# A change to a kernel

A Trainium2 kernel in Tile. Each change is traced through the code before it is run; then its result is given, and at the end why.

## The inputs

From the reference program:

~~~python
D_MODEL = 2048
BATCH = 1
SEQ = 256
DEPTH = 1
N_HEADS_A = 16
D_LAT = 256
D_HEAD_A = 128
D_ATTN = N_HEADS_A * D_HEAD_A
N_HEADS_IDX = 16
D_IDX = 64
TOPK_MAX = 256
Q_BLOCK = 128
D_RNN = 2048
N_BLK_RNN = 16
D_BLK_RNN = D_RNN // N_BLK_RNN
CONV_W = 4
LRU_C = 8.0
N_BUCKETS = 32
MAX_DIST = 128
ALPHA = (2 * DEPTH) ** 0.25
BETA = (8 * DEPTH) ** -0.25
LN_EPS = 1e-5
IN_SIZES = (N_HEADS_A * D_LAT, D_LAT, D_ATTN, N_HEADS_IDX * D_IDX, D_IDX, N_HEADS_IDX,
            D_RNN, D_RNN, D_MODEL, D_MODEL)
D_IN = sum(IN_SIZES)
SPLIT_POINTS = tuple(int(v) for v in np.cumsum(IN_SIZES)[:-1])
kernel_name = "hybrid_dsa_rglru_gated_deepnorm"
_drawn_inputs = setup_inputs
def setup_inputs(seed: int = 0) -> dict:
    key = jax.random.key(seed)
    ks = jax.random.split(key, 18)
    f32 = jnp.float32
    nrm = lambda k, shape, s: jax.random.normal(k, shape, f32) * s
    u = jax.random.uniform(ks[9], (DEPTH, D_RNN), f32, 0.9, 0.999)
    p = u ** (1.0 / LRU_C)
    lru_lambda = jnp.log(p) - jnp.log1p(-p)
    return {
        "x": jax.random.normal(ks[0], (BATCH, SEQ, D_MODEL), f32),
        "w_in": nrm(ks[1], (DEPTH, D_MODEL, D_IN), D_MODEL ** -0.5),
        "kv_norm_g": 1.0 + nrm(ks[2], (DEPTH, D_LAT), 0.02),
        "w_uv": nrm(ks[3], (DEPTH, N_HEADS_A, D_LAT, D_HEAD_A), D_LAT ** -0.5),
        "w_branch_a": nrm(ks[4], (DEPTH, D_ATTN, D_MODEL), BETA * D_ATTN ** -0.5),
        "conv_w": nrm(ks[5], (DEPTH, CONV_W, D_RNN), CONV_W ** -0.5),
        "conv_b": nrm(ks[6], (DEPTH, D_RNN), 0.02),
        "w_gate_a": nrm(ks[7], (DEPTH, N_BLK_RNN, D_BLK_RNN, D_BLK_RNN), D_BLK_RNN ** -0.5),
        "b_gate_a": nrm(ks[8], (DEPTH, D_RNN), 0.02),
        "w_gate_x": nrm(ks[10], (DEPTH, N_BLK_RNN, D_BLK_RNN, D_BLK_RNN), D_BLK_RNN ** -0.5),
        "b_gate_x": nrm(ks[11], (DEPTH, D_RNN), 0.02),
        "lru_lambda": lru_lambda,
        "w_branch_b": nrm(ks[12], (DEPTH, D_RNN, D_MODEL), BETA * D_RNN ** -0.5),
        "rel_bias": nrm(ks[13], (N_BUCKETS, N_HEADS_A), 0.5),
        "w_out": nrm(ks[14], (DEPTH, D_MODEL, D_MODEL), BETA * D_MODEL ** -0.5),
        "ln_g": 1.0 + nrm(ks[15], (DEPTH, D_MODEL), 0.02),
        "ln_b": nrm(ks[16], (DEPTH, D_MODEL), 0.02),
    }
def setup_inputs(seed=0):
    import zlib
    import numpy as np
    out = dict(_drawn_inputs(seed))
    spreads = {}
    factors = {'kv_norm_g': 8.0,
     'conv_b': 59.504,
     'w_gate_a': 32.112,
     'b_gate_a': 64.0,
     'b_gate_x': 64.0,
     'lru_lambda': 29.464,
     'rel_bias': 6.067,
     'ln_g': 7.535,
     'ln_b': 7.967,
     'w_gate_x': 8.0}
    for name, (base, spread) in spreads.items():
        noise = np.random.default_rng([zlib.crc32(name.encode()), seed]).standard_normal(out[name].shape)
        drawn = base * np.exp(spread * noise) if base else spread * noise
        out[name] = __import__('jax').numpy.asarray(drawn.astype(out[name].dtype))
    for name, factor in factors.items():
        out[name] = (out[name] * factor).astype(out[name].dtype)
    return out
~~~

## The kernel

This version passes the check below. Parts that the changes do not touch are left out, as marked.

~~~python
import math
from contextlib import ExitStack
import numpy as np
import concourse.bass as bass
import concourse.tile as tile
from concourse import mybir
from concourse._compat import with_exitstack
from concourse.masks import make_identity
F32 = mybir.dt.float32
F32R = mybir.dt.float32r
AF = mybir.ActivationFunctionType
OP = mybir.AluOpType
PSUM = bass.MemoryType.PSUM
DRAM = bass.MemoryType.DRAM
P = 128
T = 256
DM = 2048
KT = DM // P
# ... lines 19 to 38 left out
A_Q = A_K + DI
NA = A_Q + 4 * P
VL = 512
HG = 4
SLAB = HG * VL
CHUNKS = ("ga", "ba", "gb", "bb")
def col_jobs():
    jobs = [("qi", i) for i in range(4, 8)]
    jobs += [("ag", i) for i in range(16)]
    jobs += [("q", i) for i in range(2 * NH)]
# ... lines 49 to 69 stand in the diff
    return steps[:1] if i == 3 else steps[i - 4:i - 3] if i > 4 else []
def ticks(job):
    return 16 if job[0] in CHUNKS else 4
class Rows:
    def __init__(self, parts):
        self.parts = parts
    def __getitem__(self, key):
        p, k, c = key
        if isinstance(k, slice):
            e = k.start // (KT // 2)
            return self.parts[e][p, k.start - e * (KT // 2):k.stop - e * (KT // 2), c]
        return self.parts[k // (KT // 2)][p, k % (KT // 2), c]
@with_exitstack
def layer(ctx, tc, ar, out):
    nc = tc.nc
    jobs = col_jobs()
    at, end = {}, 0
# ... lines 87 to 92 stand in the diff
    wpool = ctx.enter_context(pool("wpool"))
    big = ctx.enter_context(pool("big"))
    ev = ctx.enter_context(pool("ev"))
    psum = ctx.enter_context(tc.tile_pool(name="psum", bufs=1, space=PSUM))
    dram = ctx.enter_context(tc.tile_pool(name="dram", bufs=1, space=DRAM))
    ctx.enter_context(tc.manual_schedule())
    def f(ap):
        return ap.bitcast(F32)
    def hi_of(hi, src):
        nc.scalar.activation(hi, src, AF.Copy)
    def lo_of(lo, src, hi):
        nc.vector.tensor_sub(lo, src, f(hi))
    accs, auxs = [0, 1, 2, 3], [4, 5, 6, 7]
    def bank(n, name):
        return psum.tile([P, 512], F32, name=name, tag=f"bank{n}", bufs=1)
    def acc_tile(name):
        accs.append(accs.pop(0))
        return bank(accs[-1], name)
    def aux_tile(name):
        auxs.append(auxs.pop(0))
        return bank(auxs[-1], name)
# ... lines 114 to 121 left out
    def spawn(t, gen):
        agenda.setdefault(t, []).append(gen)
    def tick(t):
        for gen in agenda.pop(t, []):
            try:
                wait = next(gen)
            except StopIteration:
                continue
            spawn(t + (wait or 1), gen)
    zero = const.tile([P, P], mybir.dt.bfloat16, name="zero")
    nc.vector.memset(zero, 0.0)
    one = const.tile([P, 1], F32, name="one")
    nc.vector.memset(one, 1.0)
    nc.scalar.activation(one, one, AF.Copy)
    eps = const.tile([P, 1], F32, name="eps")
    nc.vector.memset(eps, EPS)
    ident = const.tile([P, P], F32, name="ident")
    make_identity(nc, ident)
    params = const.tile([P, 8, 16], F32, name="params")
    causal = const.tile([P, 2, T], F32, name="causal", tag="causal", bufs=1)
    mask = const.tile([P, 2, T], F32, name="mask")
    kvg = const.tile([P, DL], F32, name="kvg")
    relb = const.tile([P, P], F32, name="relb")
    c8 = const.tile([P, 16], F32, name="c8")
    nc8 = const.tile([P, 16], F32, name="nc8")
    xs = Rows([big.tile([P, KT // 2, 2 * T], F32R, name=f"xs{e}", tag=f"xs{e}", bufs=1) for e in range(2)])
    dv = dram.tile([NH, VL], F32, name="dv")
    dz = [dram.tile([P, HG, VL], F32, name=f"dz{g}") for g in range(NH // HG)]
    tiles = [job for job in jobs if job[0] not in CHUNKS]
    halves, where = [], {}
    for job in jobs:
        if job[0] == "q" and job[1] % 8 == 4:
            where["uv", job[1] // 8] = len(halves)
            halves.append(("wuv", job[1] // 8, 0))
        for pc in range(8 if job[0] in CHUNKS else 2):
            step = seven(job) and (seven(job)[0], seven(job)[1][pc])
            if step and step[1] is not None:
                where[step] = len(halves)
                halves += [(step[0] + e, step[1], 0) for e in "ab"]
            where[job, pc] = len(halves)
            halves.append(("w" + job[0], job[1], pc) if job[0] in CHUNKS else ("wt", tiles.index(job), pc))
        if job[0] == "q":
# ... lines 164 to 172 stand in the diff
    st = {"load": 0, "split": 0}
    def load_to(n):
        while st["load"] < min(n, len(halves)):
            i = st["load"]
            kind, a, s = halves[i]
            st["load"] += 1
            if kind in ("s1b", "s2b", "t1b") or kind in ("j2", "j4") and a % 2:
                continue
            if kind == "s1a":
                nc.sync.dma_start(form[a], ar["wgb"][0, 4 + a // 2, :, a % 2, :])
            if kind == "t1a":
                if a == 0:
                    t2.append(big.tile([P, KT // 2, 2 * T], F32, name="t2", tag="xs0", bufs=1))
                nc.sync.dma_start(t2[0][:, a, :], ar["wbb"][1, 4 + a // 2, :, a % 2, :])
            raw = wpool.tile([P, 1024], F32, name=f"raw{i}", tag="raw", bufs=4)
            raws[i] = raw
            if kind == "t2":
                nc.sync.dma_start(raw[:, :512], ar["wbb"][0, 4 + a // 2, :, a % 2, :])
                continue
            if kind == "wt":
                src = ar["wt"][a, :, s * 8:(s + 1) * 8, :].rearrange("p k c -> p (k c)")
            elif kind == "j1":
                src = ar["wj"][a].rearrange("p k c -> p (k c)")
            elif kind in ("j2", "j3", "j4"):
                src = {"j2": ar["wgb"][3, 4 + a // 2], "j3": ar["wga"][2, a], "j4": ar["wga"][2, 4 + a // 2]}[kind]
                src = src.rearrange("p k c -> p (k c)")
            elif kind in ("s1a", "s2a"):
                src = ar["ws"][a + (8 if kind == "s2a" else 0)].rearrange("p k c -> p (k c)")
            elif kind == "t1a":
                src = ar["wbp"][a].rearrange("p k c -> p (k c)")
            elif kind == "t3":
                src = ar["wbb"][1, 4 + a].rearrange("p k c -> p (k c)")
            else:
                src = ar[kind][a, s].rearrange("p k c -> p (k c)")
            nc.sync.dma_start(raw, src)
    form = {}
    t2 = []
    def sums(i):
        kind, k, _ = halves[i]
        if kind in ("j2", "j4") and k % 2:
            i = next(n for n in reversed(range(i)) if halves[n][:2] == (kind, k - 1))
# ... lines 214 to 226 left out
        if kind == "t2":
            return nc.vector.tensor_sub(raw[:, 512:], t2[0][:, k, :], raw[:, :512])
        nc.vector.tensor_sub(raw[:, 512:], raw[:, 512:], raw[:, :512])
        if kind == "t1a":
            return nc.vector.tensor_sub(t2[0][:, k, :], t2[0][:, k, :], raw[:, 512:])
        nc.vector.tensor_sub(form[k], form[k], raw[:, 512:])
    def split_to(n):
        while st["split"] < min(n, len(halves)):
            i = st["split"]
            kind, k, _ = halves[i]
            follower = halves[i + 1][0] if i + 1 < len(halves) else None
            if follower in ("s1a", "t1a"):
                load_to(i + 2)
                sums(i + 1)
            load_to(i + 1)
            if NZ <= i < NZ + 4:
                raw = raws.pop(i)
                pieces = []
                for e in range(2):
                    late = i == NZ + 3 and e == 1
                    hi, lo = slot(f"wh{i}_{e}", late=late), slot(f"wl{i}_{e}", late=late)
# ... lines 248 to 250 left out
                    pieces.append((hi, lo))
                parts[i] = pieces
            else:
                if kind in ("s1b", "t1b"):
                    raw = raws.pop(i - 1)
                    v2 = form[k] if kind == "s1b" else t2[0][:, k, :]
                    nc.vector.tensor_sub(raw[:, 512:], v2, raw[:, :512])
                    src = [(slice(0, 512), v2), (slice(512, 1024), raw[:, 512:])]
                elif kind == "j1":
                    src = [(slice(0, 512), raws.pop(i)[:, :512]), (slice(512, 1024), form[k])]
                elif kind in ("j2", "j4"):
                    n = i if k % 2 == 0 else next(n for n in reversed(range(i)) if halves[n][:2] == (kind, k - 1))
                    raw = raws.pop(n) if k % 2 else raws[n]
# ... lines 264 to 266 left out
                else:
                    raw = raws[i] if kind in ("s1a", "t1a") else raws.pop(i)
# ... lines 269 to 277 left out
                parts[i] = (hi, lo)
            if follower in ("j1", "j2", "j3", "j4", "t2"):
                load_to(i + 2)
                sums(i + 1)
            st["split"] += 1
# ... lines 283 to 285 left out
    def mm6(o, pairs):
        n = len(pairs)
        for i, ((sh, sl), (mh, ml)) in enumerate(pairs):
# ... lines 289 to 298 left out
    with pool("pha", side="right") as pha:
# ... lines 300 to 311 left out
        def split_a(k):
            xr, wr = ins[k]
            hi_of(xs[:, k, :T], xr)
            lo_of(xs[:, k, T:], xr, xs[:, k, :T])
# ... lines 316 to 387 left out
    def post_a():
# ... lines 389 to 391 left out
        tmp = idx.tile([P, 3, 2], F32, name="rt")
# ... lines 393 to 438 left out
    def scores(i):
# ... lines 440 to 447 left out
        for g in range(2):
            rl.append(idx.tile([P, 2 * T], F32, name=f"rl{i}_{g}", tag="rl", bufs=4))
# ... lines 450 to 515 left out
    def values(g):
        i = where["uv", g]
        split_to(i + 5)
        load_to(i + 9)
        hi, lo = parts.pop(i)
# ... lines 521 to 524 left out
        split_to(i + 6)
        load_to(i + 10)
        def post():
            hi = att.tile([P, 2, 4 * P], F32R, name=f"vh{g}", tag="vh", bufs=2)
            lo = att.tile([P, 2, 4 * P], F32R, name=f"vl{g}", tag="vl", bufs=2)
            for s in range(2):
                hi_of(hi[:, s, :], pss[s])
            yield
            for s in range(2):
                lo_of(lo[:, s, :], pss[s], hi[:, s, :])
            vs[g] = (hi, lo)
        return post()
    qs = {}
    def post_q(i, ps):
        h, d = divmod(i, 2)
        s = yield from evac(ps, f"q{i}")
# ... lines 541 to 546 left out
    us = {}
    def head(h):
        q = qs.pop(h)
# ... lines 550 to 556 left out
        bm = bias.pop(h)
# ... lines 558 to 601 left out
        s = yield from evac(ps, f"pv{h}")
        yield
        u = tmp_tile(f"ua{h}", "u", 2)
        nc.vector.tensor_mul(u, s, gates.pop(("ag", h))[:, h % 2 * T:(h % 2 + 1) * T])
        yield
        us[h] = slot(f"ua{h}", late=h > 13)
        hi_of(us[h][:, :T], u)
        yield
        lo_of(us[h][:, T:], u, us[h][:, :T])
    gates = {}
    def post_ag(i, ps):
# ... lines 613 to 615 left out
        s = yield from evac(ps, f"ag{i}")
# ... lines 617 to 620 left out
    def post_ga(i, pss):
        for t in range(2):
            g = gates["ga", i, t] = gate_tile(f"ga{i}_{t}")
            nc.scalar.activation(g, pss[t], AF.Sigmoid)
            yield
    def post_gb(i, pss):
        for t in range(2):
            g = gates["gb", i, t] = gate_tile(f"gb{i}_{t}", "form")
# ... lines 629 to 635 left out
    def gate_bb(i):
        for t in range(2):
            g = gates["gb", i, t]
            nc.scalar.activation(g, g, AF.Sigmoid)
            yield 2
    def merge(i, t, product):
        g = gates["gb", i, t]
        nc.vector.tensor_mul(g, g, product)
        nc.vector.tensor_add(g, g, gates.pop(("ga", i, t)))
    def turn(i, banks):
        gs = [gates.pop(("gb", i, t)) for t in range(2)]
        for e in range(2):
            ps = bank(banks[e], f"psm{i}_{e}").rearrange("p (d s) -> p d s", d=2)
            for d in range(2):
                for t in range(2):
                    c = slice((2 * e + d) * P, (2 * e + d + 1) * P)
                    nc.tensor.transpose(ps[:, d, t * P:(t + 1) * P], gs[t][:, c], ident)
            yield
            d = slice(4 * i + 2 * e, 4 * i + 2 * e + 2)
# ... lines 655 to 666 stand in the diff
        m, e, z, q = (t[:, i, :] for i in range(4))
        nc.vector.tensor_scalar(m, lam, -1.0, None, op0=OP.mult)
        yield
        nc.vector.tensor_tensor(e, m, lam, op=OP.min)
        yield
        nc.scalar.activation(e, e, AF.Exp)
        yield
        nc.vector.tensor_scalar(z, e, 2.0, None, op0=OP.add)
        yield
        nc.vector.reciprocal(z, z)
# ... lines 677 to 706 left out
    def post_xr(n, ps):
        xp = rp.tile([P, T + 3], F32, name=f"xp{n}", tag="xp", bufs=2)
        nc.gpsimd.memset(xp[:, 0:3], 0.0)
        yield from evac(ps, f"xr{n}", dst=xp[:, 3:])
# ... lines 711 to 754 left out
    def post_rg(n, ps):
        s = yield from evac(ps, f"rg{n}")
# ... lines 757 to 769 left out
        us[n] = slot(f"ub{n}", late=n > 13)
        hi_of(us[n][:, :T], u)
        yield
        lo_of(us[n][:, T:], u, us[n][:, :T])
# ... lines 774 to 777 left out
    def load_norm():
        for e, k in enumerate(("lng", "lnb")):
            nc.gpsimd.dma_start(gb[e], ar[k].to_broadcast([P, DM]))
            yield 10
    S = {}
    def load_quarters(n):
        x = [gate_tile(f"form{n}_{j}", "form") for j in range(8)]
        form.update(enumerate(x))
# ... lines 786 to 790 left out
    def four(x, j):
        first, second = (x[e].rearrange("p (k t) -> p k t", k=2) for e in (j, j + 4))
        return [v[:, :, c] for v in (first, second) for c in (slice(0, P), slice(P, T))]
    def rows2(t):
        return t.rearrange("p (k t) -> p k t", k=2)
    def quarter_sums():
        x = yield from load_quarters(1)
# ... lines 798 to 801 left out
        for j in range(4):
# ... lines 803 to 805 left out
            v = [rows2(tmp_tile(f"sum{j}_{i}", tag, bufs))
                 for i, (tag, bufs) in enumerate((("g", 2), ("g", 2), ("u", 2), ("r", 3)))]
# ... lines 808 to 819 left out
    SJ = {}
    def early_sums():
        x = yield from load_quarters(0)
        yield 8
        homes = {(s, j): slot(f"sj{s}_{j}").rearrange("p (k e t) -> p k e t", k=2, e=2)
                 for s, j in [(1, j) for j in range(4)] + [(s, j) for j in range(4) for s in (2, 4)]}
        for j in range(4):
            yield 2
            a11, a21, a12, a22 = four(x, j)
            v = {s: rows2(tmp_tile(f"sumj{j}_{s}", tag, 2)) for s, tag in ((1, "g"), (2, "g"), (4, "u"))}
# ... lines 830 to 840 left out
    def late_sum(j):
        d = rows2(tmp_tile(f"s3d_{j}", "s"))
        x = [f(xs[:, 2 * j:2 * j + 2, c:c + P]) for c in (0, P, T, T + P)]
# ... lines 844 to 847 left out
        if j % 2:
            spare = const.tile([P, 2, T], F32R, name=f"spare{j}", tag="causal", bufs=1)
            hi, lo = (spare[:, i, :] for i in range(2))
        else:
            hi, lo = (ev.tile([P, T], F32R, name=f"s3{i}_{j}", tag="g", bufs=2) for i in "hl")
# ... lines 853 to 860 left out
    def quarter_step(job, k):
        i = where[job, k]
        split_to(i + 5)
        load_to(i + 9)
        def a(row, t):
            return xs[:, row, t * P:(t + 1) * P], xs[:, row, T + t * P:T + (t + 1) * P]
        todo = {"j1": lambda: ((1, a(k, 0)), (5, SJ[1, k])),
                "j2": lambda: ((3, SJ[4, k]), (6, SJ[2, k])),
                "j3": lambda: ((7, SJ[3, 2 * k]), (7, SJ[3, 2 * k + 1])),
                "j4": lambda: ((2, a(8 + k, 0)), (4, a(8 + k, 1)))}[job]()
        if k == 0:
            for p in sorted({p for p, _ in todo}):
                psj[p] = bank(3 if p in (1, 2, 3) else 7, f"psj_{p}")
        for e, (p, (mh, ml)) in enumerate(todo):
            hi, lo = (v[:, e * 512:(e + 1) * 512] for v in parts[i])
            last = k == (3 if job == "j3" else 7) and (p != 7 or e == 1)
# ... lines 877 to 879 left out
        parts.pop(i)
        split_to(i + 6)
        load_to(i + 10)
# ... lines 883 to 887 left out
    def after_j2():
# ... lines 889 to 893 left out
        gates["gb", 3, 0] = gate_tile("gb3_0")
        nc.vector.tensor_add(gates["gb", 3, 0], psj[3], cq["c"])
    def after_j3():
        nc.vector.tensor_add(cq["b"], psj[7], cq["b"])
        yield
        gates["gb", 3, 1] = gate_tile("gb3_1")
        nc.vector.tensor_add(gates["gb", 3, 1], psj[7], cq["c"])
    def after_j4():
# ... lines 902 to 904 left out
        accs.insert(0, 3)
        auxs.append(7)
# ... lines 907 to 910 left out
    after = {"j1": after_j1, "j2": after_j2, "j3": after_j3, "j4": after_j4}
    ps7 = {}
    def seven_step(phase, k):
        i = where[phase, k]
        split_to(i + 5)
        load_to(i + 9)
        def a(row, t):
            return xs[:, row, t * P:(t + 1) * P], xs[:, row, T + t * P:T + (t + 1) * P]
        todo = {"s1": ((1, a(k, 0), i, 0), (5, S[1, k], i, 1), (6, S[2, k], i + 1, 0), (7, S[3, k], i + 1, 1)),
                "s2": ((2, a(8 + k, 0), i, 0), (3, S[4, k], i, 1), (4, a(8 + k, 1), i + 1, 0))}[phase]
        if k == 0:
            for p, *_ in todo:
                ps7[p] = aux_tile(f"ps7_{p}")
        for p, (mh, ml), n, e in todo:
            hi, lo = (v[:, e * 512:(e + 1) * 512] for v in parts[n])
            nc.tensor.matmul(ps7[p], mh, hi, start=k == 0, stop=False)
            nc.tensor.matmul(ps7[p], mh, lo, start=False, stop=False)
            nc.tensor.matmul(ps7[p], ml, hi, start=False, stop=k == 7)
            if e == 1:
                split_to(i + 6)
                load_to(i + 10)
        for n in (i, i + 1):
            parts.pop(n)
        split_to(i + 7)
        load_to(i + 11)
# ... lines 936 to 945 left out
    def after_s2():
# ... lines 947 to 949 left out
        for t in range(2):
            gates["gb", 0, t] = gate_tile(f"gb0_{t}", "form")
        yield
        nc.vector.tensor_add(gates["gb", 0, 0], ps7[3], u4)
        nc.scalar.activation(gates["gb", 0, 1], c22, AF.Copy)
        for t, v in enumerate((u1, u3)):
            g = gates["ga", 3, t] = gate_tile(f"ga3_{t}", "form")
            nc.scalar.activation(g, v, AF.Sigmoid)
    SB = {}
    psb = {}
    def branch_sums(g):
        a, b = slice(4 * g, 4 * g + 4), slice(8 + 4 * g, 12 + 4 * g)
        if g == 0:
            SB.update((i, sp.tile([P, 2, 8, P], F32R, name=f"sb{i}", tag="s", bufs=4)) for i in range(1, 5))
# ... lines 964 to 967 left out
        nc.vector.tensor_sub(x[2], x[1], x[2])
        nc.vector.tensor_sub(x[4], x[4], x[2])
        yield
        for i in SB:
            hi_of(SB[i][:, 0, a, :], x[i])
        yield 2
        for i in SB:
            lo_of(SB[i][:, 1, a, :], x[i], SB[i][:, 0, a, :])
            if i == 2:
# ... lines 977 to 989 stand in the diff
                    psb[p] = bank(n, f"psb_{p}")
        elif phase == "t2":
            todo = ((2, a(8 + k, 0), i, 0), (4, a(8 + k, 1), i, 1))
            if k == 0:
# ... lines 994 to 1000 stand in the diff
            first = k == 0 and (phase != "t3" or e == 0)
            last = k == (3 if phase == "t3" else 7) and (phase != "t3" or e == 1)
            nc.tensor.matmul(psb[p], mh, hi, start=first, stop=False)
            nc.tensor.matmul(psb[p], mh, lo, start=False, stop=False)
            nc.tensor.matmul(psb[p], ml, hi, start=False, stop=last)
            if phase == "t1" and n == 2:
                parts.pop(i + 1)
                split_to(i + 6)
                load_to(i + 10)
        parts.pop(i)
        if phase == "t1":
            split_to(i + 7)
            load_to(i + 11)
    def after_t1():
        nonlocal gb
        u = sp.tile([P, 4, 512], F32, name="ubranch", tag="s", bufs=4)
        gb = [sp.tile([P, DM], F32, name=f"gb{e}", tag="s", bufs=4) for e in range(2)]
        psb["u"] = [u[:, i, :] for i in range(4)]
        u1, u3, u4, c22 = psb["u"]
        nc.scalar.activation(u1, psb[1], AF.Copy)
        nc.vector.tensor_add(u4, psb[6], u1)
        nc.vector.tensor_add(u3, psb[7], u4)
        nc.vector.tensor_add(c22, psb[5], u3)
        nc.vector.tensor_add(u4, psb[5], u4)
        yield
        yield from load_norm()
    def after_t2():
        u1, u3, u4, c22 = psb["u"]
        xs.parts[0] = big.tile([P, KT // 2, 2 * T], F32R, name="m0", tag="xs0", bufs=1)
        nc.vector.tensor_add(u1, psb[2], u1)
        merge(0, 0, u1)
        nc.vector.tensor_sub(u3, u3, psb[4])
        yield
        merge(0, 1, u3)
# ... lines 1035 to 1049 stand in the diff
        spawn(D0 + t, late_sum(j))
    spawn(at["ga", 0] + 2, quarter_sums())
    spawn(0, post_a())
    for i in range(4):
        spawn(1 + i, post_qi(i, psq[i]))
    spawn(25, rel())
    spawn(D0 + 118, lru_consts())
    for i in range(8):
        spawn(12 + 8 * (i // 2) + 2 * (i % 2), scores(i))
    spawn(13 + 4 * 7 + 6, top_keys())
    for h in range(NH):
        spawn(D0 + 8 * h + 9, load_bias(h))
        spawn(D0 + 8 * h + 18, head(h))
    for q in range(4):
        spawn(C0 + 4 if q == 0 else C0 + 16 * q - 3, load_wg(q))
    for n in range(16):
        spawn(G0 + 14 + 4 * n // 3, decay(n))
# ... lines 1067 to 1075 stand in the diff
        hi, lo = w[i] if isinstance(w, list) else (p[:, i * 512:(i + 1) * 512] for p in w)
        mh = xd[:, t * P:(t + 1) * P]
        ml = xd[:, T + t * P:T + (t + 1) * P]
        nc.tensor.matmul(o, mh, hi, start=d == first, stop=False)
        nc.tensor.matmul(o, mh, lo, start=False, stop=False)
        nc.tensor.matmul(o, ml, hi, start=False, stop=d == final)
    def seams(t):
        nonlocal att_stack, att, rnn_stack, rp, dec_stack, v, fin, y, sp
        if t == D0:
            idx_stack.close()
            att_stack = ExitStack()
            att = att_stack.enter_context(pool("att", side="right"))
        if t == C0:
            att_stack.close()
            rnn_stack = ExitStack()
            rp = rnn_stack.enter_context(pool("rnn", side="right"))
        if t == G0 + 14:
            rnn_stack.close()
            sp = ctx.enter_context(pool("spool", side="right"))
            dec_stack = ExitStack()
            v = dec_stack.enter_context(pool("dec", side="right")).tile([P, 16, T], F32, name="decay")
        if t == FIN:
            dec_stack.close()
            fin = ctx.enter_context(pool("fin", side="right"))
            y = [fin.tile([P, DM], F32, name=f"y{e}") for e in range(2)]
            spawn(t, load_rows())
    att_stack = att = rnn_stack = rp = dec_stack = v = fin = y = gb = sp = None
    def chunk(kind, i):
        rhs = us if kind in ("ba", "bb") else {k: xs[:, k, :] for k in range(KT)}
        pss = [acc_tile(f"ps_{kind}{i}_{t}") for t in range(2)]
        phase, steps = seven((kind, i)) or (None, (None,) * 8)
        for qt in range(16):
# ... lines 1108 to 1120 stand in the diff
            if qt % 2:
                parts.pop(n)
            tick(t)
            if qt % 2 == 0:
                split_to(n + 5)
                load_to(n + 9)
        spawn(t + 1, posts[kind](i, pss))
    def pair(kind, i):
        t0 = at[kind, i]
        pss = [acc_tile(f"ps_{kind}{i + e}") for e in range(2)]
        for qt in range(8):
            t = t0 + qt
            seams(t)
            high, e, half = qt < 4, qt // 2 % 2, qt % 2
            n0 = where[(kind, i), 0]
            n = n0 + 2 * e + half
            w = parts[n][0 if high else 1]
            for kk in range(8):
                mm(pss[e], w[:, kk * P:(kk + 1) * P], xs[:, half * 8 + kk, :], high, high and half + kk == 0,
                   not high and half == 1 and kk == 7)
            if not high:
                parts.pop(n)
            tick(t)
            split_to(n + 5 if not high else n0 + 5)
            load_to(n + 9 if not high else n0 + 9)
            if not high and half:
                spawn(t + 1, posts[kind](i + e, pss[e]))
    def single(i):
        t0 = at["q", i]
        if i % 8 == 4:
            spawn(t0, values(i // 8))
        if i == 0:
            accs.remove(3)
            auxs.remove(7)
        ps = acc_tile(f"ps_q{i}")
        for qt, high in enumerate((True, False, False, True)):
            t, half = t0 + qt, qt // 2
            seams(t)
            n = where[("q", i), half]
            w = parts[n][0 if high else 1]
            for kk in range(8):
                mm(ps, w[:, kk * P:(kk + 1) * P], xs[:, half * 8 + kk, :], high, qt + kk == 0, qt == 3 and kk == 7)
            if qt % 2:
                parts.pop(n)
            tick(t)
            split_to(n + (6 if qt % 2 else 5))
            load_to(n + (10 if qt % 2 else 9))
        spawn(t0 + 4, post_q(i, ps))
        for job, k in quarters(i):
            quarter_step(job, k)
            if k == (3 if job == "j3" else 7):
                spawn(t0 + 4, after[job]())
    for kind, i in jobs:
        if kind in CHUNKS:
            chunk(kind, i)
        elif kind == "q":
# ... lines 1177 to 1185 stand in the diff
            nc.vector.scalar_tensor_tensor(to, y[t][:, c], ALPHA, ps, op0=OP.mult, op1=OP.add)
        nc.vector.bn_stats(st6[t][:, e, :], to)
        rows.append((t, c, to))
    eye = const.tile([P, P], F32R, name="eye")
    mcol = const.tile([P, P], F32R, name="mcol")
    mrow = const.tile([P, P], F32R, name="mrow")
    minus = const.tile([P, 2], F32, name="minus")
    ay, yg, ng = [], [], []
    def scaled_rows():
        ay.extend(gt.tile([P, 512], F32R, name=f"ay{e}", tag="gate", bufs=8) for e in range(2))
        ng.extend(gt.tile([P, 512], F32R, name=f"ng{ec}", tag="form", bufs=8) for ec in range(3))
# ... lines 1197 to 1203 left out
        for ec in range(3):
            yield 2
            g = gb[0][:, ec * 512:(ec + 1) * 512]
            hi_of(ng[ec], g)
            yield
            q = slice(32, 64)
            lo_of(ng[ec][q], g[q], ng[ec][q])
    def out_post(ec, pss):
        c = slice(ec * 512, (ec + 1) * 512)
        for t in range(2):
            residual(t, c, ec, pss[t])
            yield
        v = y[1][:, c]
        yg.append([gt.tile([P, 512], F32R, name=f"yg{ec}_{e}", tag="gate", bufs=8) for e in range(2)])
        nc.vector.tensor_mul(v, v, gb[0][:, c])
        yield
        hi_of(yg[ec][0], v)
        yield
        lo_of(yg[ec][1], v, yg[ec][0])
    rows = []
    def normalise(t):
        mean = mv[t][:, 0:1]
        nc.vector.bn_aggr(mv[t], st6[t])
        mine, theirs = [], []
        for c, v in [(c, v) for u, c, v in rows if u == t]:
            if c.start == 512:
                theirs.append((slice(512, 768), v[:, :256]))
                mine.append((slice(768, 1024), v[:, 256:]))
            else:
                (theirs if c.start == 1024 else mine).append((c, v))
        theirs.sort(key=lambda r: -r[0].start)
        def centre(c, v):
            nc.vector.scalar_tensor_tensor(v, v, mean, gb[0][:, c], op0=OP.subtract, op1=OP.mult)
        def finish(c, v):
            nc.vector.scalar_tensor_tensor(y[t][:, c], v, r, gb[1][:, c], op0=OP.mult, op1=OP.add)
            nc.sync.dma_start(out[t * P:(t + 1) * P, c], y[t][:, c])
        root = rsqrt(mv[t][:, 1:2], [tmp[t][:, i:i + 1] for i in range(3)], 1.0)
        next(root)
        nc.vector.tensor_scalar(tmp[t][:, 3:4], mean, -1.0, None, op0=OP.mult)
        for c, v in theirs:
            nc.scalar.activation(y[t][:, c], v, AF.Identity, bias=tmp[t][:, 3:4])
            nc.gpsimd.tensor_mul(y[t][:, c], y[t][:, c], gb[0][:, c])
# ... lines 1246 to 1251 left out
        for c, v in theirs:
            nc.scalar.activation(y[t][:, c], y[t][:, c], AF.Identity, scale=r)
            nc.gpsimd.tensor_add(y[t][:, c], y[t][:, c], gb[1][:, c])
# ... lines 1255 to 1260 left out
    def normalise_last():
        t = 1
        mean = mv[t][:, 0:1]
        psz = rows[-1][2]
        cs = [slice(ec * 512, (ec + 1) * 512) for ec in range(4)]
        order = (2, 1, 0)
        ps = {ec: bank(n, f"psn{ec}") for ec, n in zip(order, (5, 6, accs[3]))}
        for ec in order:
            for e in range(2):
                nc.tensor.matmul(ps[ec], eye, yg[ec][e], start=e == 0, stop=False)
        nc.vector.bn_aggr(mv[t], st6[t])
        root = rsqrt(mv[t][:, 1:2], [tmp[t][:, i:i + 1] for i in range(3)], 1.0)
# ... lines 1273 to 1277 left out
        pm = bank(accs[2], "pm")
        nc.tensor.matmul(pm[:, :P], mcol, eye, start=True, stop=True)
        hi_of(mrow, pm[:, :P])
        for ec in order:
            nc.tensor.matmul(ps[ec], mrow, ng[ec], start=False, stop=True)
        next(root)
        try:
            next(root)
        except StopIteration as e:
            r = e.value
        theirs = [(cs[2], ps[2])]
        for c, v in theirs:
            nc.scalar.activation(y[t][:, c], v, AF.Identity, scale=r)
            nc.gpsimd.tensor_add(y[t][:, c], y[t][:, c], gb[1][:, c])
        for c, v in theirs:
            nc.scalar.dma_start(out[t * P:(t + 1) * P, c], y[t][:, c])
        nc.vector.scalar_tensor_tensor(psz, psz, mean, gb[0][:, cs[3]], op0=OP.subtract, op1=OP.mult)
# ... lines 1295 to 1338 stand in the diff
            for e in range(2):
                nc.tensor.matmul(ps, eye, ay[e], start=e == 0, stop=False)
        for n in range(NZ, NZ + 8):
            for i in range(2):
                d = 2 * (n - NZ) + i
                products(ps, parts[n], i, d, xs[:, d, :], t, first=-1 if t else 0)
            tick(t0)
            t0 += 1
            split_to(len(halves))
        residual(t, slice(3 * 512, 4 * 512), 3, ps, done=t == 1)
# ... lines 1349 to 1353 left out
def t5_bucket(dist):
# ... lines 1355 to 1357 left out
    return np.where(n < 16, n, np.minimum(large, 31))
def lay_out(x, w_in, kv_norm_g, w_uv, w_branch_a, conv_w, conv_b, w_gate_a, b_gate_a,
# ... lines 1360 to 1362 left out
    ar["xT"] = x[0].T.reshape(KT, P, T)
    ar["xres"] = x[0]
    ar["wA"] = np.concatenate([w[:, O_C:O_C + DL], w[:, O_WI:O_WI + NI], w[:, O_KI:O_KI + DI],
                               w[:, O_QI:O_QI + 4 * P]], axis=1).reshape(KT, P, NA)
    src = {"qi": O_QI, "ag": O_AG, "q": O_Q, "xr": O_XR, "rg": O_RG}
    tiles = [job for job in col_jobs() if job[0] not in CHUNKS]
    wt = np.empty((len(tiles), P, KT, P), np.float32)
    for j, (kind, i) in enumerate(tiles):
        o = src[kind] + i * P
        wt[j] = w[:, o:o + P].reshape(KT, P, P).transpose(1, 0, 2)
    ar["wt"] = wt
    for kind, m in (("ga", w[:, O_GA:O_GA + DM]), ("gb", w[:, O_GB:O_GB + DM]),
                    ("ba", w_branch_a[0]), ("bb", w_branch_b[0]), ("o", w_out[0])):
        ar["w" + kind] = m.reshape(8, 2, P, 4, 512).transpose(3, 0, 2, 1, 4)
    ar["ws"] = np.stack([w[:, O_GA + 3 * 512:O_GA + 4 * 512].reshape(KT, P, 512),
                         w[:, O_GB:O_GB + 512].reshape(KT, P, 512)], axis=2)
    wb = w_branch_b[0, :DM // 2].reshape(KT // 2, P, 4, 512)
    ar["wbp"] = wb[:, :, :2]
    ar["wj"] = np.stack([w[:DM // 2, O_GA + 2 * 512:O_GA + 3 * 512].reshape(KT // 2, P, 512),
                         w[:DM // 2, O_GB + 3 * 512:O_GB + 4 * 512].reshape(KT // 2, P, 512)], axis=2)
# ... lines 1383 to 1389 left out
    ar["causal"] = np.where(t[None, :] <= t[:, None], np.float32(0), np.float32(NEG)).reshape(2, P, T).transpose(1, 0, 2)
    ar["onehot"] = (np.arange(P)[:, None] == t5_bucket(T - 1 - np.arange(VL))[None, :]).astype(np.float32)
    return {k: np.ascontiguousarray(v) for k, v in ar.items()}
def kernel(**inputs):
    import concourse.bacc as _bacc
    from concourse.bass_utils import run_bass_kernel_spmd as _run
    arrays = lay_out(**{k: np.asarray(v) for k, v in inputs.items()})
    nc = _bacc.Bacc("TRN2", target_bir_lowering=False, num_devices=1,
                    dynamic_dma_scratch_size=4096)
    aps = {k: nc.dram_tensor(f"in_{k}", a.shape, mybir.dt.from_np(a.dtype), kind="ExternalInput").ap()
           for k, a in arrays.items()}
# ... lines 1401 to 1403 left out
    r = _run(nc, [{f"in_{k}": a for k, a in arrays.items()}], core_ids=[0])
    return r.results[0]["out_0"].reshape(1, T, DM)
~~~

## The check

Each version is built for the chip and then run in the instruction-level simulator with its race detector on. The run must end, and the outputs must be finite and agree with the reference within bounds. A version can fail by a data race, a semaphore race, a deadlock, NaN or inf, wrong values, a read of memory that it has not written, or a refusal by the build. The simulator fills memory that was never written with NaN and refuses most reads of bytes that still belong to an earlier tile. Tile gives a tile its slot at its first write; tiles of one tag take their slots in the order in which the code first writes them, while other ready work may be reordered; a deadlock over slots is found when the kernel is built.

## Change 1, to the kernel above

~~~diff
--- before.py
+++ after.py
@@ -49,21 +49,25 @@
     jobs += [("ga", i) for i in range(2)] + [("ba", i) for i in range(4)]
     jobs += [("xr", i) for i in range(16)]
     jobs += [("gb", i) for i in range(1, 3)] + [("rg", i) for i in range(16)]
-    jobs += [("bb", i) for i in (2, 3)]
     return jobs
 def seven(job):
     return {("ba", 1): ("s1", (0, None, 1, None, 2, None, 3, None)),
             ("ba", 2): ("s1", (4, None, 5, None, 6, None, 7, None)),
-            ("ba", 3): ("s2", tuple(range(8))),
-            ("bb", 3): ("t1", tuple(range(8)))}.get(job)
+            ("ba", 3): ("s2", tuple(range(8)))}.get(job)
+TICKS = {"bb": 2, "o": 2, "t1": 2, "t2": 1, "t3": 1}
+LAST = (("t1", 7), ("t2", 7), ("t3", 3))
+TURN = {2: 5, 3: 3}
 def tail_order():
-    order = []
-    for pc in range(4, 8):
-        order += [("o", 0, pc), ("t2", 2 * pc - 8), ("t2", 2 * pc - 7)]
-    for pc in range(4, 8):
-        order += [("o", 1, pc), ("t3", pc - 4)]
-    order += [("o", ec, 2 * e + pc) for e in range(2) for ec in range(2) for pc in range(2)]
-    return order + [("o", 2, pc) for pc in range(8)]
+    order = [("bb", 2, pc) for pc in range(8)]
+    for pc in range(8):
+        order += [("t1", pc // 2)] if pc % 2 == 0 else []
+        order += [("bb", 3, pc)]
+    order += [("o", 0, 4), ("t1", 4), ("o", 0, 5), ("t1", 5), ("o", 1, 4), ("t1", 6), ("o", 1, 5), ("t1", 7)]
+    for i, o in enumerate([(0, 6), (1, 6), (0, 7), (1, 7), (2, 4), (2, 5), (2, 6), (2, 7)]):
+        order += [("o", *o), ("t2", i)]
+    order += [("t3", i) for i in range(4)]
+    order += [("o", ec, pc) for pc in range(2) for ec in range(3)]
+    return order + [("o", ec, pc) for ec in range(3) for pc in (2, 3)]
 def quarters(i):
     steps = [("j1", k) for k in range(8)] + [("j2", k) for k in range(8)]
     steps += [("j3", k) for k in range(4)] + [("j4", k) for k in range(8)]
@@ -87,6 +91,10 @@
     for job in jobs:
         at[job] = end
         end += ticks(job)
+    B0 = end
+    for item in tail_order():
+        at[item] = end
+        end += TICKS[item[0]]
     def pool(name, side=None, **kw):
         return tc.tile_pool(name=name, bufs=1, side=side, **kw)
     const = ctx.enter_context(pool("const"))
@@ -164,9 +172,12 @@
             for step in quarters(job[1]):
                 where[step] = len(halves)
                 halves.append((*step, 0))
-    for job in tail_order():
-        where[job] = len(halves)
-        halves.append(("wo", *job[1:]) if job[0] == "o" else (*job, 0))
+    for item in tail_order():
+        where[item] = len(halves)
+        if item[0] == "t1":
+            halves += [(item[0] + e, item[1], 0) for e in "ab"]
+        else:
+            halves.append(("w" + item[0], *item[1:]) if item[0] in ("o", "bb") else (*item, 0))
     NZ = len(halves)
     halves += [("wo", 3, pc) for pc in range(8)]
     raws, parts = {}, {}
@@ -655,12 +666,11 @@
             hi_of(xs[:, d, :T], ps)
             lo_of(xs[:, d, T:], ps, xs[:, d, :T])
     def post_bb(i, pss):
-        banks = accs[:2] if i == 2 else accs[2:]
         for t in range(2):
             merge(i, t, pss[t])
             yield
-        yield 2 if i == 3 else 5
-        yield from turn(i, banks)
+        yield TURN[i]
+        yield from turn(i, (0, 1) if i == 2 else (2, 3))
     def lru_consts():
         lam = params[:, 7, :]
         t = const.tile([P, 4, 16], F32, name="lru")
@@ -977,13 +987,13 @@
                 yield
     def branch_step(phase, k):
         i = where[phase, k]
+        split_to(i + 5)
+        load_to(i + 9)
         def a(row, t):
             return us[row][:, t * P:(t + 1) * P], us[row][:, T + t * P:T + (t + 1) * P]
         def s(n, k):
             return SB[n][:, 0, k, :], SB[n][:, 1, k, :]
         if phase == "t1":
-            split_to(i + 5)
-            load_to(i + 9)
             todo = ((1, a(k, 0), i, 0), (6, s(2, k), i + 1, 0), (7, s(3, k), i + 1, 1), (5, s(1, k), i, 1))
             if k == 0:
                 for p, n in ((1, 4), (6, 5), (7, 6), (5, 7)):
@@ -994,7 +1004,7 @@
                 psb[2], psb[4] = bank(4, "psb_2"), bank(5, "psb_4")
         else:
             if k == 0:
-                psb[3] = bank(7, "psb_3")
+                psb[3] = bank(4, "psb_3")
             todo = tuple((3, s(4, 2 * k + e), i, e) for e in range(2))
         for n, (p, (mh, ml), m, e) in enumerate(todo):
             hi, lo = (w[:, e * 512:(e + 1) * 512] for w in parts[m])
@@ -1035,15 +1045,15 @@
         yield
         merge(1, 1, c22)
         yield
-        yield from turn(0, (5, 6))
+        yield from turn(0, (5, 5))
     def after_t3():
         u1, u3, u4, c22 = psb["u"]
         nc.vector.tensor_add(u4, psb[3], u4)
         merge(1, 0, u4)
         yield
-        yield from turn(1, (5, 6))
+        yield from turn(1, (5, 4))
     posts = {"qi": post_qi, "ag": post_ag, "q": post_q, "ga": post_ga, "ba": post_ba, "xr": post_xr,
-             "rg": post_rg, "gb": post_gb, "bb": post_bb}
+             "rg": post_rg, "gb": post_gb}
     D0, C0, G0 = at["q", 0], at["xr", 0], at["gb", 1]
     spawn(D0 - 30, early_sums())
     for j, t in enumerate((76, 79, 83, 87)):
@@ -1067,9 +1077,8 @@
     for q in range(4):
         spawn(G0 + 37 + q // 2, roots(q))
     for i in range(4):
-        spawn(at["bb", max(i, 2)] + (4, 8, 4, 4)[i] + (0 if i > 1 else 2), gate_bb(i))
-    B0 = at["bb", 2]
-    FIN = B0 + 15
+        spawn(B0 + (16, 20, 4, 24)[i], gate_bb(i))
+    FIN = B0 + 16
     spawn(B0 - 5, branch_sums(0))
     spawn(B0 + 8, branch_sums(1))
     def products(o, w, i, d, xd, t, first=0, final=KT - 1):
@@ -1108,13 +1117,8 @@
             t, n = at[kind, i] + qt, where[(kind, i), qt // 2]
             seams(t)
             if qt % 2 == 0 and steps[qt // 2] is not None:
-                if phase == "t1":
-                    branch_step(phase, steps[qt // 2])
-                    if steps[qt // 2] == 7:
-                        spawn(t, after_t1())
-                else:
-                    seven_step(phase, steps[qt // 2])
-                if steps[qt // 2] == 7 and phase != "t1":
+                seven_step(phase, steps[qt // 2])
+                if steps[qt // 2] == 7:
                     spawn(t, after_s1() if phase == "s1" else after_s2())
             for e in range(2):
                 products(pss[e], parts[n], qt % 2, qt, rhs[qt], e)
@@ -1177,9 +1181,9 @@
             single(i)
         elif i % 2 == 0:
             pair(kind, i)
-    st6 = [fin.tile([P, 4, 6], F32, name=f"st{t}") for t in range(2)]
-    mv = [fin.tile([P, 2], F32, name=f"mv{t}") for t in range(2)]
-    tmp = [fin.tile([P, 4], F32, name=f"lt{t}") for t in range(2)]
+    st6 = [const.tile([P, 4, 6], F32, name=f"st{t}") for t in range(2)]
+    mv = [const.tile([P, 2], F32, name=f"mv{t}") for t in range(2)]
+    tmp = [const.tile([P, 4], F32, name=f"lt{t}") for t in range(2)]
     def residual(t, c, e, ps, done=False):
         to = ps if done else y[t][:, c]
         if not done:
@@ -1295,44 +1299,50 @@
         for c, v in [(cs[3], psz), (cs[1], ps[1]), (cs[0], ps[0])]:
             nc.vector.scalar_tensor_tensor(y[t][:, c], v, r, gb[1][:, c], op0=OP.mult, op1=OP.add)
             nc.sync.dma_start(out[t * P:(t + 1) * P, c], y[t][:, c])
-    t0 = end
-    pso = {(ec, t): bank(accs[2 * ec + t], f"pso{ec}_{t}") for ec in range(1) for t in range(2)}
-    first = {0: 8, 1: 8, 2: 0}
-    final = {0: 7, 1: 7, 2: KT - 1}
-    count = {}
-    for job in tail_order():
-        n = where[job]
+    accs[:] = range(4)
+    auxs[:] = range(4, 8)
+    banks = {("bb", 2): (0, 1), ("bb", 3): (2, 3), ("o", 0): (0, 1), ("o", 1): (2, 3), ("o", 2): (6, 7)}
+    order = tail_order()
+    todo = {}
+    for item in order:
+        if item[0] in ("bb", "o"):
+            todo.setdefault(item[:2], []).append(2 * item[2])
+    rows_of = {k: (v[0], v[-1] + 1) for k, v in todo.items()}
+    sums_of = {}
+    first_o2 = NZ - 8
+    for item in order:
+        n, t0 = where[item], at[item]
         ahead = max(0, n - NZ + 9) // 2
-        if job[0] == "o":
-            _, ec, pc = job
-            if job == ("o", 2, 0):
+        if item[0] in ("bb", "o"):
+            key, pc = item[:2], item[2]
+            if key not in sums_of:
+                sums_of[key] = [bank(b, f"ps_{key[0]}{key[1]}_{t}") for t, b in enumerate(banks[key])]
+            if n == NZ - 8:
                 spawn(t0, scaled_rows())
-            if (ec, 0) not in pso:
-                b = accs[2:] if ec == 1 else (4, 7)
-                pso.update(((ec, t), bank(b[t], f"pso{ec}_{t}")) for t in range(2))
             for i in range(2):
                 d = 2 * pc + i
                 for t in range(2):
-                    products(pso[ec, t], parts[n], i, d, xs[:, d, :], t, first[ec], final[ec])
-                tick(t0)
-                t0 += 1
+                    products(sums_of[key][t], parts[n], i, d, us[d] if key[0] == "bb" else xs[:, d, :], t, *rows_of[key])
+                seams(t0 + i)
+                tick(t0 + i)
                 if i == 0:
                     split_to(n + 5 + ahead)
                     load_to(n + 9 + ahead)
             parts.pop(n)
-            count[ec] = count.get(ec, 0) + 1
-            if count[ec] == 8:
-                spawn(t0, out_post(ec, [pso[ec, t] for t in range(2)]))
+            todo[key].pop(0)
+            if not todo[key]:
+                post = post_bb if key[0] == "bb" else out_post
+                spawn(t0 + 2, post(key[1], sums_of[key]))
         else:
-            branch_step(*job)
-            tick(t0)
-            t0 += 1
+            branch_step(*item)
+            for i in range(TICKS[item[0]]):
+                seams(t0 + i)
+                tick(t0 + i)
             split_to(n + 6)
             load_to(n + 10)
-            if job == ("t2", 7):
-                spawn(t0, after_t2())
-            if job == ("t3", 3):
-                spawn(t0, after_t3())
+            if item in LAST:
+                spawn(t0 + TICKS[item[0]], {"t1": after_t1, "t2": after_t2, "t3": after_t3}[item[0]]())
+    t0 = end
     for t in range(2):
         ps = bank(accs[t], f"psz{t}")
         if t:
~~~

### Trace

**Step 1. The hunks in order.**
- `col_jobs` drops bb 2 and 3. `seven` drops t1. `TICKS`, `LAST` and `TURN` appear, and `tail_order` is rebuilt.
- `B0 = end`; every tail item gets an `at` time.
- `halves`: t1 takes two entries; bb joins the tail.
- `post_bb`: turns use banks (0, 1) for i=2 and (2, 3) for i=3, with delays `TURN[i]`.
- `branch_step`: `split_to`/`load_to` now run for every phase. `psb_3` moves from bank 7 to bank 4.
- `turn(0)` uses banks (5, 5), `turn(1)` uses (5, 4).
- `gate_bb` spawn times; `FIN = B0 + 16`. `chunk` loses its t1 branch.
- `st6`, `mv` and `tmp` move from `fin` to `const`.
- The tail loop is rewritten: bank table, `rows_of`, seams, spawns by `at`.

**Step 2. The tail clock, relative to B0.** The eight bb2 items at 2 ticks fill 0–15. The bb3 run has 8×2 + 4×2 = 24 ticks, 16–39. Then o04 40, t1,4 42, o05 44, t1,5 46, o14 48, t1,6 50, o15 52, t1,7 54–55. Eight (o, t2) pairs at 3 ticks fill 56–79, so t2,7 is at 79. The four t3 items take 80, 81, 82 and 83. `("o", 0, 0)` is next, at 84. Then o10 86, o20 88, o01 90, o11 92, o21 94, o02 96, o03 98, and so on to o23 106; end is 108.

**Step 3. Are start and stop of each sum right?** `rows_of = {k: (v[0], v[-1] + 1)...}`. For bb2, v is 0, 2, …, 14, giving (0, 15). For o0, v is 8, 10, 12, 14, 0, 2, 4, 6, giving (8, 7); o1 and o2 are the same. `rows_of` is built before `todo[key].pop(0)` empties the lists. The first and last products carry start and stop, as the first-matmul rule of the Trainium skill's PSUM page wants.

**Step 4. Do rows 8–15 of xs get written before o reads them?** `post_bb(2)` spawns at 14+2 = 16: merges at 16 and 17, `yield TURN[i]` of 5 at 18, transposes at 23, hi/lo of rows 8–9 at 24 and of rows 10–11 at 25. The first reader is o04 at 40. `post_bb(3)` spawns at 40: merges at 40 and 41, delay 3 from 42, transposes at 45, rows 12–13 at 46 and 14–15 at 47. The reader is o06 at 56. Both have slack.

**Step 5. Banks 0–3 and 6–7.** o0 first writes banks 0 and 1 at 40, after turn(2) ended at 25. o1 first writes 2 and 3 at 48, after turn(3) ended at 47. o2 opens 6 and 7 at 68; `psb[7]` and `psb[5]` there were read in `after_t1` at 56. No overlap.

**Step 6. Gates and the pool s.** gb2 gets its sigmoid at 4 and 6, before merge at 16; gb3 at 24 and 26, before 40; gb0 and gb1 at 16–22, before 80. `after_t1` at 56 takes three of the four "s" slots, those of sb1–sb3, last read by t1,7 at 54. sb4 stays for t3. These close.

**Step 7. Bank 4 at tick 80.** `psb[3] = bank(4, "psb_3")` is first written in `branch_step("t3", 0)`, emitted before `tick(80)`, while `nc.vector.tensor_add(u1, psb[2], u1)` is emitted inside that tick. So the new tile's first matmul must wait for a vector read that stands later in the code. Is it a cycle? The add needs only t2 matmuls already issued, and the vector work ahead of it is the splitting up to `i + 5`, emitted before the t3 matmuls. No printed line makes that add depend on a t3 matmul, so TensorE stalls a little and continues. The `slot` lines are left out, so this closes only as far as the printed lines show.

**Step 8. Rows 0–7: `after_t2` tick by tick.** It is spawned at `t0 + TICKS[item[0]]` = 79 + 1 = 80.
- Tick 80: `xs.parts[0] = big.tile(... name="m0", tag="xs0" ...)`, the u1 add, merge(0, 0), the u3 subtract, `yield`.
- Tick 81: `merge(0, 1, u3)`, `yield`.
- Tick 82: `merge(1, 1, c22)`, `yield`.
- Tick 83: `turn(0, (5, 5))` emits the e=0 transposes, then the `yield` that stands before the copies.
- Tick 84: `hi_of(xs[:, d, :T], ps)` and `lo_of(...)` for rows 0–1, then the e=1 transposes.
- Tick 85: rows 2–3.

Using bank 5 twice is sound in itself: the first tile's copies are emitted before the second's transposes.

**Step 9. Does `("o", 0, 0)` read row 0 after that write?** Its `t0` is 84. The loop body for i=0, d=0 runs `products(sums_of[key][t], parts[n], i, d, us[d] if key[0] == "bb" else xs[:, d, :], ...)` for t = 0 and 1, then `seams(t0 + i)`, then `tick(t0 + i)`. So the products for d=0 are emitted before tick 84.

`Rows.__getitem__` with k=0 gives `self.parts[0][p, 0, c]`, and `parts[0]` has been m0 since tick 80. The matmuls take `xd[:, t * P:(t + 1) * P]` and its low half as stationary operands from m0 row 0.

Who wrote m0 row 0 by then? Its only writer is turn(0), whose first copy comes in tick 84, after these matmuls. No other printed writer targets `m0`. The d=1 products come after tick 84 and are fine. The six matmuls of d=0 (three per t) therefore read m0 before its first write.

**Step 10. Could anything put the write first?** Dependencies follow code order: the later `hi_of` becomes a write after this read, never before it. Tile gives a slot at first write, so m0 owns no bytes when it is read; tag xs0 last held `t2`. The read is of a tile nothing has written, on every schedule. o10 and o20, at 86 and 88, read row 0 correctly.

**Step 11. The remaining readers.** Rows 2–3 are written at 85 and read by o01 at 90. `after_t3` spawns at 84: merge, transposes at 85, rows 4–5 at 86, rows 6–7 at 87; o02 reads row 4 at 96. turn(1)'s bank 5 tile at 85 follows turn(0)'s second tile, whose copies are also in tick 85; `after_t2`'s generator was put in that tick's agenda in tick 84. Order within the agenda decides, and at most there is a stall.

**Step 12. The unused name and the scratch.** `first_o2` is never read. `scaled_rows` now spawns at NZ-8, which is o11 at 92, after all gates were popped by 85. `st6`, `mv` and `tmp` add under 300 bytes per partition to `const`; no total can be formed.

**Step 13. Weighing.** Step 9 is certain and independent of timing: one tick is missing between turn(0)'s first copies and o00's first products. It should be met as a read of a tile that was never written, either where the tile is tracked or as NaN-filled bytes in the simulator. A build refusal or a slot deadlock over m0, or NaN in the output, is a less likely face of the same fault. Step 7 ranks well below it. The forecast is a failure by an unwritten read.

Verdict before the run: it reads memory that it has not written, or goes out of bounds (chance of passing: 8 in 100).

### Result

The version read memory that it had not written, or went out of bounds.

~~~text
RuntimeError: Attempt to read data for sbuf tensor m0_9853 (id: 1737) accessed memory that's potentially conflicting with
  - t2_8914 (line 196, id: 1578)
~~~

## Trying a fix

Step 9 found this fault: the tile `m0_9853` of the message is the one whose row 0 `("o", 0, 0)` reads at d=0, one tick too early, and `t2_8914` is the earlier holder of tag `xs0`. A repair must emit the first copies of `turn(0)` by tick 83; spawning before the last tick also removes the inversion of step 7.

~~~diff
--- before.py
+++ after.py
@@ -1336,4 +1336,6 @@
         else:
             branch_step(*item)
+            if item in LAST:
+                spawn(t0 + TICKS[item[0]] - 1, {"t1": after_t1, "t2": after_t2, "t3": after_t3}[item[0]]())
             for i in range(TICKS[item[0]]):
                 seams(t0 + i)
@@ -1341,6 +1343,4 @@
             split_to(n + 6)
             load_to(n + 10)
-            if item in LAST:
-                spawn(t0 + TICKS[item[0]], {"t1": after_t1, "t2": after_t2, "t3": after_t3}[item[0]]())
     t0 = end
     for t in range(2):
~~~

`after_t2` now starts in tick 79, so rows 0-1 are copied in tick 83 and rows 2-3 in tick 84, before their readers. Its read of `psb[2]` also precedes the first write of `psb_3`. `after_t1` moves to 55 and `after_t3` to 83, still after their last products. Bank 5 passes from `turn(0)` to `turn(1)` in agenda order in tick 84. The left-out slot and pool lines may hide a second fault, which is the main doubt. Chance of passing: 77 in 100.

The patched version passed the check.

The run confirms that copies of rows 0–1 emitted in tick 83 come before their first reader; the patched version was not run on a chip. The patch cures the order and leaves the items of the change's tail in their places. The "must" of the try holds only while the first products of `("o", 0, 0)` are emitted before tick 84: emitting them after the copies of that tick would also put the write first. The shift of `after_t1` and `after_t3` was not needed for row 0, and no run tested it alone. Dropping the `yield` after `merge(1, 1, c22)` was another place to mend.

## Why change 1 failed

The rule is in the code: a row must be emitted as written before a product reads it, because Tile takes dependencies in code order. Before the change, four pairs of an `o` item and a `t3` item, 12 ticks in all, stood between `("t2", 7)` and the first item that read rows 0–7, so the copies of rows 0–3 had long been emitted.

A chip would be harmed too (not run): the write of row 0 is ordered after the read, so the matmuls would multiply leftover `t2` bytes into the sums of output columns 0–511, which the row statistics of the normalisation also take in.

The trace in hindsight. Steps 8 and 9 decided it and hold for row 0; step 9's "No other printed writer targets `m0`" does not reach further, since `turn(1, (5, 4))` writes rows 4–7. The scratch of step 12 holds 240 bytes of data per partition; with each tile padded to a multiple of 32 bytes it takes 320 in `const`, so "under 300 bytes" holds for the data alone. Step 7's doubt, a bank 4 deadlock, rested partly on the left-out `slot` lines. No slot deadlock was reported, and the patched version does not have that order, since `psb[2]` is read in tick 79 and `psb_3` opens at 80. Step 11's doubt closes in the code: `after_t2` was queued into tick 84 first, so it leads in 85. In the patched version the same holds one tick earlier.

To carry over. When a schedule's items are reordered, count ticks from the last producing item through every yield to the first copy, and compare with the first consumer, noting whether the consumer is emitted before or after the tick call.
